# A change to a kernel

A Trainium2 kernel in Tile. Each change is traced through the code before it is run; then its result is given, and at the end why.

## The inputs

From the reference program:

~~~python
D_MODEL = 1024
BATCH = 1
SEQ = 256
DEPTH = 2
N_HEADS = 16
N_KV_HEADS = 4
HEAD_DIM = D_MODEL // N_HEADS
GROUP = N_HEADS // N_KV_HEADS
QKV_DIM = (N_HEADS + 2 * N_KV_HEADS) * HEAD_DIM
ROT_DIM = HEAD_DIM // 4
ROPE_THETA = 500000.0
MOBA_BLOCK = 256
MOBA_TOPK = 3
MOBA_QCHUNK = 16
SWA_WINDOW = 128
D_FF = 3584
N_EXPERTS = 8
TOP_K = 2
PLE_DIM = 256
LN_EPS = 1e-5
N_EVEN = (DEPTH + 1) // 2
N_ODD = DEPTH // 2
kernel_name = "moba_swa_sink_deepnorm_moe_hybrid"
_drawn_inputs = setup_inputs
def setup_inputs(seed: int = 0) -> dict:
    key = jax.random.key(seed)
    ks = jax.random.split(key, 20)
    f32 = jnp.float32
    beta = (8.0 * DEPTH) ** -0.25
    def nrm(k, shape, fan_in, scale=1.0):
        return jax.random.normal(k, shape, f32) * (scale * fan_in ** -0.5)
    x = jax.random.normal(ks[0], (BATCH, SEQ, D_MODEL), f32)
    p = jax.random.normal(ks[1], (DEPTH, BATCH, SEQ, PLE_DIM), f32)
    positions = jnp.broadcast_to(jnp.arange(SEQ, dtype=jnp.int32)[None, :], (BATCH, SEQ))
    w_qkv = nrm(ks[2], (DEPTH, D_MODEL, QKV_DIM), D_MODEL)
    w_o = nrm(ks[3], (DEPTH, N_HEADS * HEAD_DIM, D_MODEL), N_HEADS * HEAD_DIM, beta)
    ln_mix_g = 1.0 + 0.05 * jax.random.normal(ks[4], (DEPTH, D_MODEL), f32)
    ln_mix_b = 0.02 * jax.random.normal(ks[5], (DEPTH, D_MODEL), f32)
    ln_ffn_g = 1.0 + 0.05 * jax.random.normal(ks[6], (DEPTH, D_MODEL), f32)
    ln_ffn_b = 0.02 * jax.random.normal(ks[7], (DEPTH, D_MODEL), f32)
    sinks = 0.5 * jax.random.normal(ks[8], (N_ODD, N_HEADS), f32)
    w_ffn_gate = nrm(ks[9], (N_EVEN, D_MODEL, D_FF), D_MODEL)
    w_ffn_up = nrm(ks[10], (N_EVEN, D_MODEL, D_FF), D_MODEL)
    w_ffn_down = nrm(ks[11], (N_EVEN, D_FF, D_MODEL), D_FF, beta)
    w_router = nrm(ks[12], (N_ODD, D_MODEL, N_EXPERTS), D_MODEL)
    w_exp_gate = nrm(ks[13], (N_ODD, N_EXPERTS, D_MODEL, D_FF), D_MODEL)
    w_exp_up = nrm(ks[14], (N_ODD, N_EXPERTS, D_MODEL, D_FF), D_MODEL)
    w_exp_down = nrm(ks[15], (N_ODD, N_EXPERTS, D_FF, D_MODEL), D_FF, beta)
    w_ple_proj = nrm(ks[16], (DEPTH, PLE_DIM, D_MODEL), PLE_DIM, 0.5)
    w_ple_gate = nrm(ks[17], (DEPTH, D_MODEL, D_MODEL), D_MODEL)
    return {"x": x, "p": p, "positions": positions, "w_qkv": w_qkv, "w_o": w_o,
            "ln_mix_g": ln_mix_g, "ln_mix_b": ln_mix_b, "ln_ffn_g": ln_ffn_g, "ln_ffn_b": ln_ffn_b,
            "sinks": sinks, "w_ffn_gate": w_ffn_gate, "w_ffn_up": w_ffn_up, "w_ffn_down": w_ffn_down,
            "w_router": w_router, "w_exp_gate": w_exp_gate, "w_exp_up": w_exp_up, "w_exp_down": w_exp_down,
            "w_ple_proj": w_ple_proj, "w_ple_gate": w_ple_gate}
def setup_inputs(seed=0):
    import zlib
    import numpy as np
    out = dict(_drawn_inputs(seed))
    spreads = {}
    factors = {'sinks': 8.0}
    for name, (base, spread) in spreads.items():
        noise = np.random.default_rng([zlib.crc32(name.encode()), seed]).standard_normal(out[name].shape)
        drawn = base * np.exp(spread * noise) if base else spread * noise
        out[name] = __import__('jax').numpy.asarray(drawn.astype(out[name].dtype))
    for name, factor in factors.items():
        out[name] = (out[name] * factor).astype(out[name].dtype)
    return out
~~~

## The kernel

This version passes the check below. Parts that the changes do not touch are left out, as marked.

~~~python
import math
from contextlib import ExitStack, contextmanager
import numpy as np
import concourse.bass as bass
import concourse.tile as tile
from concourse import mybir
from concourse._compat import with_exitstack
from concourse.masks import make_identity
F32 = mybir.dt.float32
F32R = mybir.dt.float32r
BF16 = mybir.dt.bfloat16
I32 = mybir.dt.int32
# ... lines 13 to 17 left out
P = 128
D = 1024
S = 256
NT = S // P
KD = D // P
NH, NKV, DH = 16, 4, 64
NQ = NH * DH
NK = NKV * DH
QKV = NQ + 2 * NK
# ... lines 27 to 29 left out
DFF = 3584
NE = 8
PLE = 256
DEPTH = 2
EPS = 1e-5
ALPHA = (2.0 * DEPTH) ** 0.25
NEG = -1e30
# ... lines 37 to 67 stand in the diff
    const = ctx.enter_context(tc.tile_pool(name="const", bufs=1))
    act = ctx.enter_context(tc.tile_pool(name="act", bufs=1))
    wraw = ctx.enter_context(tc.tile_pool(name="wraw", bufs=1))
    whl = ctx.enter_context(tc.tile_pool(name="whl", bufs=1))
    ps = ctx.enter_context(tc.tile_pool(name="ps", bufs=1, space=PSUM))
    def acc_bank(name):
        return ps.tile([P, CB], F32, tag="acc", bufs=4, name=name)
    def gu_bank(name):
        return ps.tile([P, CB], F32, tag="gu", bufs=2, name=name)
    def tr_bank(name):
        return ps.tile([P, CB], F32, tag="tr", bufs=2, name=name)
# ... lines 79 to 113 stand in the diff
        pool, tag, size = ring_slot("hl")
        hi = pool.tile([P, 2048], F32R, tag=tag + "hi", bufs=size, name=f"hi_{name}")
        lo = pool.tile([P, 2048], F32R, tag=tag + "lo", bufs=size, name=f"lo_{name}")
        n = nk * cols
        pieces = [slice(i * piece, (i + 1) * piece) for i in range(n // piece)]
# ... lines 119 to 137 stand in the diff
        nc.tensor.matmul(o, xl, wh, start=False, stop=stop)
    def split_psum(hi, lo, src):
        nc.scalar.activation(hi, src, AF.Copy)
        nc.vector.tensor_tensor(lo, src, hi.bitcast(F32), op=ALU.subtract)
    @contextmanager
    def in_order(engines=("PE", "DVE", "Activation", "Pool")):
# ... lines 144 to 146 left out
        for e in engines:
            last = None
            for ins in traced[start:]:
                if ins.engine == getattr(mybir.EngineType, e):
                    if last is not None:
                        tc.add_manual_dep(ins, last.name, mybir.DependencyInfo(
# ... lines 153 to 155 left out
    for t in range(NT):
        x.append(act.tile([P, D], F32, tag=f"x{t}", name=f"x_in{t}"))
# ... lines 158 to 186 left out
    def rope_tables():
# ... lines 188 to 208 left out
        src = ang
        for n, cc in ((kh, c1), (kl, c1), (kh, c2), (kl, c2), (kk, c3)):
            nc.vector.scalar_tensor_tensor(r, n, -cc, src, op0=ALU.mult, op1=ALU.add)
            src = r
# ... lines 213 to 215 left out
        nc.vector.tensor_scalar(sinn[:, :, 0, :], sinn[:, :, 1, :], -1.0, None, op0=ALU.mult)
        nc.vector.tensor_scalar(kk, r, -1.0, None, op0=ALU.mult)
        nc.vector.tensor_tensor(kk, kk, r, op=ALU.max)
        nc.vector.tensor_scalar(kk, kk, -1.0, math.pi / 2, op0=ALU.mult, op1=ALU.add)
        nc.scalar.activation(cosd[:, :, 0, :], kk, AF.Sin)
        nc.vector.tensor_copy(cosd[:, :, 1, :], cosd[:, :, 0, :])
    def transposed(xt, t, name, bank=None):
        hi, lo = x_parts(t, name)
        for h in range(2):
            transpose_half(xt, hi, lo, h, (bank or tr_bank)(f"pt_{name}{t}{h}"))
        return hi, lo
    def x_parts(t, name):
        return [act.tile([P, KD, P], F32R, tag=f"xT{s}", bufs=2, name=f"xT{s}_{name}{t}") for s in "hl"]
    def transpose_half(xt, hi, lo, h, pt):
        for k in range(4):
            nc.tensor.transpose(pt[:, k * P:(k + 1) * P], xt[:, (4 * h + k) * P:(4 * h + k + 1) * P], ident)
# ... lines 232 to 242 stand in the diff
    def ln_stats(st, z, c):
        nc.vector.bn_stats(st[:, c, :], z[:, c * CB:(c + 1) * CB])
    def ln_scale(st, mv):
        nc.vector.bn_aggr(mv[:, 0:2], st.rearrange("p a b -> p (a b)"))
        nc.vector.tensor_scalar(mv[:, 2:3], mv[:, 1:2], EPS, None, op0=ALU.add)
        nc.gpsimd.tensor_tensor(mv[:, 3:4], mv[:, 2:3], mhalf, op=ALU.pow)
    def ln_center(z, xo, mv, lg, cs):
        nc.vector.scalar_tensor_tensor(xo[:, cs], z[:, cs], mv[:, 0:1], lg[:, cs], op0=ALU.subtract, op1=ALU.mult)
    def ln_shift(xo, mv, lb, cs):
        nc.vector.scalar_tensor_tensor(xo[:, cs], xo[:, cs], mv[:, 3:4], lb[:, cs], op0=ALU.mult, op1=ALU.add)
    halves = [slice(c * CB, (c + 1) * CB) for c in range(2)]
    def layer_norm(z, lg, lb, xo, t):
        st, mv = ln_tiles(t)
        for c in range(2):
            ln_stats(st, z, c)
        ln_scale(st, mv)
        for cs in halves:
            ln_center(z, xo, mv, lg, cs)
            ln_shift(xo, mv, lb, cs)
    def new_x(t, name):
        return act.tile([P, D], F32, tag=f"x{t}", name=f"{name}{t}")
    def ple_operands(i):
# ... lines 265 to 267 left out
        for t in range(NT):
            pt = tr_bank(f"plt{i}{t}")
# ... lines 270 to 273 left out
    def ple_proj(i, pT, unit):
        wh, wl = unit
        pj = {}
        for t in range(NT):
            for c in range(2):
                b = acc_bank(f"pj{i}{t}{c}")
                for k in range(2):
                    cs = slice(c * CB, (c + 1) * CB)
# ... lines 282 to 286 left out
    def mixer(i, x, xT, rest=None):
        odd = i % 2 == 1
        with tc.tile_pool(name=f"mix{i}", bufs=1, reuse_waits="tile") as mp:
            wq, wo = a["w_qkv"], a["w_o"]
            kT = []
            for h in range(2):
                b = xring.tile([P, 2, 2, 2, S], F32R, tag="xraw", bufs=2, name=f"kT{h}")
                kT.append((b[:, 0], b[:, 1]))
            kzb = xring.tile([P, 2048], F32, tag="xhi", bufs=1, name="kz")
# ... lines 296 to 298 left out
            qTb = xring.tile([P, NT, 2, 4, P], F32R, tag="xlo", bufs=1, name="qT")
            v = mp.tile([P, NT, NK], F32, name="v")
            for t in range(NT):
                nc.gpsimd.memset(kz[t], 0.0)
            if odd:
                sk = mp.tile([P, NH], F32, name="sk")
# ... lines 305 to 311 stand in the diff
                    wh, wl = us[k // 4]
                    mm3(b, xT[t][0][:, k, :], xT[t][1][:, k, :], wh[:, k % 4, :], wl[:, k % 4, :],
                        k == 0, k == KD - 1)
                return b
            def rope(xv, nh, t, name):
                tmp = rtmp[:, t]
                r = xv[:, :, 0:ROT].rearrange("p h (a d) -> p h a d", a=2)
                for s in range(2):
                    nc.vector.tensor_tensor(
                        tmp[:, :nh, s, :], r[:, :, 1 - s, :],
                        sinn[:, t, None, s, :].to_broadcast([P, nh, HALF]), op=ALU.mult)
                for s in range(2):
                    nc.vector.tensor_tensor(
                        r[:, :, s, :], r[:, :, s, :],
                        cosd[:, t, None, s, :].to_broadcast([P, nh, HALF]), op=ALU.mult)
                nc.vector.tensor_tensor(r, r, tmp[:, :nh], op=ALU.add)
            def keys(t, kv):
                nc.vector.tensor_copy(kz[t][:, :, DH:2 * DH], kv[:, 0:NK].rearrange("p (g d) -> p g d", g=NKV))
                nc.scalar.activation(v[:, t, :], kv[:, NK:2 * NK], AF.Copy)
                rope(kz[t][:, :, DH:2 * DH], NKV, t, "k")
            def key_parts(h):
                kTh, kTl = kT[h]
                for t in range(NT):
                    pt = tr_bank(f"kt{i}{h}{t}")
                    for gg in range(2):
                        for b in range(2):
                            c0 = DH if b == 0 else 0
                            nc.tensor.transpose(pt[:, (2 * gg + b) * P:(2 * gg + b + 1) * P],
                                                kz[t][:, 2 * h + gg, c0:c0 + P], ident)
# ... lines 341 to 349 stand in the diff
                rope(q, 8, t, "q")
                qTh, qTl = qTb[:, t, 0], qTb[:, t, 1]
                pt = tr_bank(f"qt{i}{h}{t}")
                for pr in range(4):
                    nc.tensor.transpose(pt[:, pr * P:(pr + 1) * P],
                                        q[:, 2 * pr:2 * pr + 2, :].rearrange("p h d -> p (h d)"), ident)
                split_psum(qTh, qTl, pt.rearrange("p (k t) -> p k t", k=4))
                qT[h, t] = qTh, qTl
            def scores(h, t, bank, pool):
                nkey = (t + 1) * P
                hb = CB // nkey
                qTh, qTl = qT[h, t]
                kTh, kTl = kT[h]
                sb = pool(f"s{i}{h}{t}{bank}")
                mask = m_own if t == 0 else m_two[i].rearrange("p a k -> p (a k)")
                npair = hb // 2
                for pp in range(npair):
                    pr = bank * npair + pp
                    g = pr // 2
                    o = sb[:, pp * 2 * nkey:(pp + 1) * 2 * nkey].rearrange("p (b k) -> p b k", b=2)
                    nc.tensor.matmul(o, qTh[:, pr, :], kTh[:, g, :, 0:nkey], start=pp == 0, stop=False)
                    nc.tensor.matmul(o, qTh[:, pr, :], kTl[:, g, :, 0:nkey], start=False, stop=False)
                    nc.tensor.matmul(o, qTl[:, pr, :], kTh[:, g, :, 0:nkey], start=False, stop=False)
                nc.tensor.matmul(sb, identb, mask[:, None, :].to_broadcast([P, hb, nkey]), start=False, stop=True)
                h0 = h * 8 + bank * hb
                s3 = sb.rearrange("p (h k) -> p h k", h=hb)
                sm = mp.tile([P, 3, 4], F32, tag="sm", bufs=4, name="sm")
                nm, su, rs = sm[:, 0, :hb], sm[:, 1, :hb], sm[:, 2, :hb]
                nc.vector.tensor_reduce(nm, s3, axis=AX.X, op=ALU.max, negate=True)
                if odd:
                    es = mp.tile([P, 4], F32, tag="es", bufs=4, name="es")
# ... lines 381 to 387 stand in the diff
                if odd:
                    nc.vector.tensor_tensor(su, su, es[:, :hb], op=ALU.add)
                nc.vector.reciprocal(rs, su)
                for hh in range(hb):
                    nc.vector.tensor_scalar(pm[:, hh * nkey:(hh + 1) * nkey], pm[:, hh * nkey:(hh + 1) * nkey],
                                            rs[:, hh:hh + 1], None, op0=ALU.mult)
                pt = tr_bank(f"pt{i}{h}{t}{bank}")
# ... lines 395 to 405 stand in the diff
                    for kt in range(t + 1):
                        for b in range(2):
                            hl = 2 * pr + b
                            bank, hh = hl // hb, hl % hb
                            g = (h * 8 + hl) // 4
                            nc.tensor.matmul(ob[b * DH:(b + 1) * DH, pr * P:(pr + 1) * P],
                                             v[:, kt, g * DH:(g + 1) * DH], PT[h, t, bank][:, hh * (t + 1) + kt, :],
                                             start=kt == 0, stop=kt == t)
                split_psum(aTs[t][0][:, 4 * h:4 * h + 4, :], aTs[t][1][:, 4 * h:4 * h + 4, :],
                           ob.rearrange("p (k t) -> p k t", k=4))
            def attend(h, t, pools):
                n = 2 * (t + 1)
                for bank in range(n):
                    scores(h, t, bank, pools[bank])
                values(h, t)
            warm = mp.tile([P, 1], F32, name="warm")
            nc.scalar.activation(warm, mhalf, AF.Exp)
            kvu = q_units(2)
            if rest:
                rest()
            q0u = q_units(0)
            for t in range(NT):
# ... lines 428 to 436 stand in the diff
            for t in range(NT):
                queries(0, t, qb[t])
            key_parts(1)
            pT = ple_operands(i)
            attend(0, 0, [acc_bank] * 2)
# ... lines 442 to 445 left out
            pj = ple_proj(i, pT, pp)
            attend(1, 0, [gu_bank] * 2)
            attend(1, 1, [gu_bank, gu_bank, acc_bank, acc_bank])
            xo, xT = [], []
            for t in range(NT):
                ob = [acc_bank(f"ob{i}{t}{c}") for c in range(2)]
                for h in range(2):
                    for c in range(2):
                        wh, wl = us[h, c]
                        for k in range(4):
                            mm3(ob[c], aTs[t][0][:, 4 * h + k, :], aTs[t][1][:, 4 * h + k, :],
                                wh[:, k, :], wl[:, k, :], h == 0 and k == 0, h == 1 and k == 3)
                z = residual(x, ob, t)
                xn = new_x(t, "xm")
                layer_norm(z, lg, lb, xn, t)
                xo.append(xn)
                xT.append(transposed(xn, t, f"b{i}"))
# ... lines 463 to 469 stand in the diff
            us[m] = [w_unit(src, h * 4 * P, 4, DFF, f * CB, CB, f"{m}{name}{f}{h}", piece=piece) for h in range(2)]
        order = [(m, n) for m in "gu" for n in range(len(toks))]
        if by_token:
            order.sort(key=lambda v: v[1])
        sg, hs = {}, {}
        for m, n in order:
            xh, xl = toks[n]
            b = gu_bank(f"{m}{name}{f}{n}")
            for k in range(KD):
                wh, wl = us[m][k // 4]
                mm3(b, xh[:, k, :], xl[:, k, :], wh[:, k % 4, :], wl[:, k % 4, :], k == 0, k == KD - 1)
            if m == "g":
                sg[n] = hb["sg"][(f + n) % 2]
                nc.scalar.activation(sg[n], b, AF.Silu)
            else:
                hs[n] = hb["h"][(f + n) % 2]
                nc.vector.tensor_tensor(hs[n], b, sg[n], op=ALU.mult)
        return hs
    def h_parts(fp, hv, name, bufs=2):
        pt = tr_bank(f"ht{name}")
        for j in range(4):
            nc.tensor.transpose(pt[:, j * P:(j + 1) * P], hv[:, j * P:(j + 1) * P], ident)
        return h_split(fp, pt, bufs)
    def h_split(fp, pt, bufs):
        hh = fp.tile([P, 4, P], F32R, tag="hTh", bufs=bufs, name="hTh")
        hl = fp.tile([P, 4, P], F32R, tag="hTl", bufs=bufs, name="hTl")
        split_psum(hh, hl, pt.rearrange("p (k t) -> p k t", k=4))
        return hh, hl
    def down_units(wd, off, f, name):
        src = dram(wd, off, [[1, 1]])
        return [w_unit(src, f * CB + h * 2 * P, 2, D, 0, D, f"d{name}{f}{h}") for h in range(2)]
    def down(ob, parts, us, f):
        for k in range(4):
            for c in range(2):
                down_step(ob, parts, us, f, k, c)
    def down_step(ob, parts, us, f, k, c, by_col=False):
        hh, hl = parts
        if by_col:
            wh, wl = (v[:, k, :] for v in us[c])
        else:
            wh, wl = (v[:, k % 2, halves[c]] for v in us[k // 2])
        mm3(ob[c], hh[:, k, :], hl[:, k, :], wh, wl, f == 0 and k == 0, f == NFC - 1 and k == 3)
    def residual(x, ob, t):
        z = act.tile([P, D], F32, tag=f"z{t}", name=f"z{t}")
        for c in range(2):
            cs = slice(c * CB, (c + 1) * CB)
            nc.vector.scalar_tensor_tensor(z[:, cs], x[t][:, cs], ALPHA, ob[c], op0=ALU.mult, op1=ALU.add)
        return z
    def dense_ffn(i, x, xT):
        j = i // 2
# ... lines 520 to 526 stand in the diff
            for f in range(NFC):
                hs = gate_up(hb, a["w_ffn_gate"], a["w_ffn_up"], off, f, xT, f"f{i}", f in (0, NFC - 1))
                if prev is not None:
# ... lines 530 to 536 stand in the diff
                down(ob[t], prev[t], us, NFC - 1)
                z = residual(x, ob[t], t)
# ... lines 539 to 545 stand in the diff
    iota8 = const.tile([P, NE], F32, name="iota8")
    nc.gpsimd.iota(iota8, pattern=[[1, NE]], base=0, channel_multiplier=0, allow_small_or_imprecise_dtypes=True)
    before = const.tile([P, P], BF16, name="before")
    nc.gpsimd.memset(before, 1.0)
    nc.gpsimd.affine_select(before, before, pattern=[[1, P]], compare_op=ALU.is_gt, fill=0.0,
# ... lines 551 to 553 left out
    def router_parts(j):
        wr = const.tile([P, KD, NE], F32, name="wr")
        nc.sync.dma_start(wr, a["w_router"][j].rearrange("(k p) e -> p k e", p=P))
        wrh = const.tile([P, KD, NE], F32R, name="wrh")
        wrl = const.tile([P, KD, NE], F32R, name="wrl")
        nc.scalar.activation(wrh, wr, AF.Copy)
        nc.vector.tensor_tensor(wrl, wr, wrh.bitcast(F32), op=ALU.subtract)
        return wrh, wrl
    def route(i, xT, rp, wrh, wrl):
# ... lines 563 to 578 left out
        for t in range(NT):
# ... lines 580 to 592 left out
            oh = rp.tile([P, 2, NE], F32, name=f"oh{t}")
# ... lines 594 to 600 left out
            gates.append(g)
            selb.append(sb)
            pp = tr_bank(f"pp{t}")
            nc.tensor.matmul(pp[:, :NE], before, sb, start=True, stop=t == 0)
            if t == 1:
                nc.tensor.matmul(pp[:, :NE], ones, selb[0], start=False, stop=True)
            p1 = rp.tile([P, NE], F32, name=f"p1{t}")
            nc.vector.scalar_tensor_tensor(p1, pp[:, :NE], 1.0, sb, op0=ALU.add, op1=ALU.mult)
            pos1.append(p1)
        pc = tr_bank("cnt")
        for t in range(NT):
            nc.tensor.matmul(pc[:, :NE], ones, selb[t], start=t == 0, stop=t == NT - 1)
        most = rp.tile([P, 1], F32, name="most")
        nc.vector.tensor_reduce(most, pc[:, :NE], axis=AX.X, op=ALU.max)
        mosti = rp.tile([P, 1], I32, name="mosti")
        nc.vector.tensor_copy(mosti, most)
# ... lines 617 to 634 stand in the diff
                return b
            def h_buffers():
                got = {}
                for t, n in enumerate(("sg", "h")):
                    b = act.tile([P, 2, CB], F32, tag=f"x{t}", name=n)
                    got[n] = [b[:, 0, :], b[:, 1, :]]
                return got
            gb = [first_gate(0)]
# ... lines 643 to 656 stand in the diff
            def first_chunk(e0):
                xh, xl, _, pe = e0
                g = acc_bank("sgg")
                for t in range(NT):
                    nc.tensor.matmul(g, pe[t].bitcast(F32), hb["sg"][t], start=t == 0, stop=t == NT - 1)
                nc.scalar.activation(hb["h"][1], g, AF.Copy)
                b = gu_bank("ue00")
                gate_mm(b, (xh, xl), first_u, range(KD))
                nc.vector.tensor_tensor(hb["h"][0], b, hb["h"][1], op=ALU.mult)
                return [hb["h"][0]]
            def gather(fp, e, p1):
                pe = []
                for t in range(NT):
                    q = fp.tile([P, C], F32R, tag=f"pe{t}", bufs=2, name=f"pe{t}")
                    nc.vector.tensor_scalar(q, iota1, p1[t][:, e:e + 1], None, op0=ALU.is_equal)
                    pe.append(q)
                out2 = []
                for s in range(2):
                    g = act.tile([P, KD, P], F32R, tag=("xTh", "xTl")[s], bufs=2, name=f"xe{s}_{e}")
                    for h in range(2):
                        pg = tr_bank(f"pg{e}{s}{h}")
                        for k in range(4):
                            ks = slice((4 * h + k) * P, (4 * h + k + 1) * P)
                            for t in range(NT):
                                nc.tensor.matmul(pg[:, k * C:(k + 1) * C], xs[t][s][:, ks], pe[t],
                                                 start=t == 0, stop=t == NT - 1)
                        dst = g[:, 4 * h:4 * h + 4, :].rearrange("p k t -> p (k t)")
                        if s == 0:
                            nc.scalar.activation(dst, pg, AF.Copy)
                        else:
                            nc.vector.tensor_copy(dst, pg)
                    out2.append(g)
                pt = tr_bank(f"ppt{e}")
                for t in range(NT):
                    nc.tensor.transpose(pt[:, t * P:(t + 1) * P], pe[t].bitcast(F32), ident)
                peT = fp.tile([P, NT, P], F32R, tag="peT", bufs=2, name="peT")
                nc.scalar.activation(peT.rearrange("p a b -> p (a b)"), pt[:, :NT * P], AF.Copy)
                return out2[0], out2[1], peT, pe
            def scatter_parts(fp, ob, c):
                oh = fp.tile([P, CB], F32R, tag="oh", bufs=1, name="oh")
                ol = fp.tile([P, CB], F32R, tag="ol", bufs=1, name="ol")
                split_psum(oh, ol, ob[c])
                return oh, ol
            def scatter_mm(sp, peT, parts, t):
                for n, o in enumerate(parts):
                    nc.tensor.matmul(sp, peT[:, t, :], o, start=n == 0, stop=n == 1)
            def scatter_add(sp, e, peT, parts, c, t):
                scatter_mm(sp, peT, parts, t)
                scatter_sum(sp, e, c, t)
            def scatter_sum(sp, e, c, t):
                nc.vector.scalar_tensor_tensor(y[t][:, halves[c]], sp, gates[t][:, e:e + 1], y[t][:, halves[c]],
                                               op0=ALU.mult, op1=ALU.add)
            def scatter(fp, e, ob, peT):
                for c in range(2):
                    parts = scatter_parts(fp, ob, c)
                    for t in range(NT):
                        scatter_add(tr_bank(f"sp{e}{c}{t}"), e, peT, parts, c, t)
            def experts(fp, p1, name, first=None):
                got = {0: gather(fp, 0, p1)}
                prev = None
                pend = None
                def finish(prev):
                    pe, pf, parts, ob = prev
                    us = down_units(a["w_exp_down"], (j * NE + pe) * D * DFF, pf, f"{name}{pe}")
                    down(ob, parts, us, pf)
                    return (pe, ob) if pf == NFC - 1 else None
                for e in range(NE):
                    xh, xl = got[e][:2]
                    off = (j * NE + e) * D * DFF
                    ob = [acc_bank(f"eo{name}{e}{c}") for c in range(2)]
                    for f in range(NFC):
                        ready = first is not None and e == 0 and f == 0
# ... lines 729 to 736 stand in the diff
                        if prev is not None:
                            pend = finish(prev)
                        parts = h_parts(fp, hs[0], f"{name}{e}{f}")
                        prev = (e, f, parts, ob)
                        if f == 3 and e + 1 < NE:
                            got[e + 1] = gather(fp, e + 1, p1)
                if first is not None:
                    return prev[2], prev[3], got[NE - 1][2]
                pend = finish(prev)
                scatter(fp, pend[0], pend[1], got[pend[0]][2])
            def ending(parts, ob, peT, oparts, xo, sig):
# ... lines 748 to 758 stand in the diff
                    for k in range(4):
                        down_step(ob, parts, us, f, k, 0, True)
                    turn["hl"] = 0
                    us.append(w_split(raws[1]))
                    pg = [w_parts(r, CB) for r in raws[2:5]]
                    o0 = oparts(ob, 0)
                    high, low = [p[1] for p in pg], [p[2] for p in pg]
                    for n in range(4):
                        high[0](n)
                    low[0](0)
                    for k in range(2):
                        down_step(ob, parts, us, f, k, 1, True)
                    scatter_add(sp[0][0], e, peT, o0, 0, 0)
                    scatter_mm(sp[1][0], peT, o0, 1)
                    low[0](1)
                    for k in range(2, 4):
                        down_step(ob, parts, us, f, k, 1, True)
                    o1 = oparts(ob, 1)
                    ln_stats(st0, y[0], 0)
# ... lines 778 to 792 stand in the diff
                        ln_shift(xo[0], mv0, lb, cs)
                    scatter_sum(sp[1][0], e, 0, 1)
                    transpose_half(xo[0], *xh[0], 0, tr_bank("c00"))
                    scatter_sum(sp[1][1], e, 1, 1)
                    transpose_half(xo[0], *xh[0], 1, tr_bank("c01"))
                    turn["hl"] = 1
                    pg.append(w_parts(raws[5], CB))
                    units = [p[0] for p in pg]
                    for n in range(4):
# ... lines 802 to 808 stand in the diff
                    b = [acc_bank(f"pl{c}") for c in range(2)]
                    gate_mm(b[0], xh[0], units[:2], range(KD))
                    s = gate_sigmoid(b[0], sig(0, 0))
                    gate_mm(b[1], xh[0], units[2:], range(5))
                    for cs in halves:
                        ln_center(y[1], xo[1], mv1, lg, cs)
                    for cs in halves:
                        ln_shift(xo[1], mv1, lb, cs)
                    for h in range(2):
                        transpose_half(xo[1], *xh[1], h, gu_bank(f"c1{h}"))
                    gate_mm(b[1], xh[0], units[2:], range(5, KD))
# ... lines 820 to 844 stand in the diff
                        q = fp.tile([P, NE], F32, name=f"pos2{t}")
# ... lines 846 to 853 stand in the diff
    def gate_mm(b, xT, units, ks):
        xh, xl = xT
        for u in range(2):
            steps = [k for k in ks if k // 4 == u]
            wh, wl = units[u]
            for k in steps:
                nc.tensor.matmul(b, xh[:, k, :], wh[:, k % 4, :], start=k == 0, stop=False)
                nc.tensor.matmul(b, xh[:, k, :], wl[:, k % 4, :], start=False, stop=False)
            for k in steps:
                nc.tensor.matmul(b, xl[:, k, :], wh[:, k % 4, :], start=False, stop=k == KD - 1)
# ... lines 864 to 866 left out
    def gate_out(x, t, cs, s, pj, emit):
        nc.vector.tensor_tensor(s, s, pj, op=ALU.mult)
        nc.vector.tensor_tensor(x[t][:, cs], s, x[t][:, cs], op=ALU.add)
        if emit:
            nc.sync.dma_start(out[0, t * P:(t + 1) * P, cs], x[t][:, cs])
    def ple_token(x, t, xT, pj, us, sig, emit):
        for c in range(2):
            s = sig(t, c)
            parts = 2 if emit and (t, c) == (NT - 1, 1) else 1
            n = CB // parts
            for m in range(parts):
                b = acc_bank(f"pg{t}{c}{m}")[:, :n]
                cs = slice(m * n, (m + 1) * n)
# ... lines 880 to 887 left out
    for i in range(DEPTH):
# ... lines 889 to 894 left out
        else:
            x = dense_ffn(i, x, xT)
            us = [w_unit(*b) for b in ple_gate_blocks(i)]
            xT = [transposed(x[t], t, f"c{i}") for t in range(NT)]
            for t in range(NT):
                ple_token(x, t, xT[t], pj, us, lambda t, c: act.tile([P, CB], F32, tag=f"z{t}", name="sig"), False)
# ... lines 901 to 918 left out
~~~

## The check

Each version is built for the chip and then run in the instruction-level simulator with its race detector on. The run must end, and the outputs must be finite and agree with the reference within bounds. A version can fail by a data race, a semaphore race, a deadlock, NaN or inf, wrong values, a read of memory that it has not written, or a refusal by the build. The simulator fills memory that was never written with NaN and refuses most reads of bytes that still belong to an earlier tile. Tile gives a tile its slot at its first write; tiles of one tag take their slots in the order in which the code first writes them, while other ready work may be reordered; a deadlock over slots is found when the kernel is built.

## Change 1, to the kernel above

~~~diff
--- before.py
+++ after.py
@@ -37,31 +37,10 @@
 CB = 512
 NFC = DFF // CB
 C = 128
-RAW, HL = 3, 4
-PIECE = 1024
-Q_PIECE = 512
-WO_PIECE = 1024
-PM = 2
-MOWN = False
-FFN3 = True
-HTB = 2
-KEEP = False
-POOL = False
-OWN_FIRST = False
-LAZY = True
-XLO = "v"
-FP = 512
-SGC = True
-NB = 1
-PRE = "vvv"
-POST = "gvgv"
-LP = 512
-LP2 = 512
-TF = True
-def ENG(nc, e):
-    return {"v": nc.vector, "g": nc.gpsimd}[e]
-ACT_PT = True
-FP2 = 1024
+XHL = True
+Z = False
+L = False
+DLX = False
 @with_exitstack
 def trunk(ctx: ExitStack, tc: tile.TileContext, a: dict, out: bass.AP):
     nc = tc.nc
@@ -79,35 +58,30 @@
     def dram(t, offset, ap):
         return bass.AP(tensor=t.tensor, offset=t.offset + offset, ap=ap)
     xring = ctx.enter_context(tc.tile_pool(name="xring", bufs=1))
-    standing = (wraw, "raw", RAW, whl, "", HL)
-    second = (xring, "xraw", 2, xring, "x", 1)
-    rings = [standing]
-    turn = {"raw": 0, "hl": 0}
+    standing = [(wraw, "raw", 3)], [(whl, "", 4)]
+    second = [(xring, "xraw", 2)], [(xring, "x", 1)]
+    rings = {}
+    turn = {}
+    def use_rings(raw, hl):
+        rings["raw"], rings["hl"] = raw, hl
+        turn["raw"] = turn["hl"] = 0
     def ring_slot(kind):
-        n = turn[kind]
+        k = turn[kind] % sum(z[2] for z in rings[kind])
         turn[kind] += 1
-        sizes = [r[:3] if kind == "raw" else r[3:] for r in rings]
-        if kind == "hl" and OWN_FIRST:
-            sizes.reverse()
-        k = n % sum(z[2] for z in sizes)
-        for z in sizes:
+        for z in rings[kind]:
             if k < z[2]:
                 return z
             k -= z[2]
-    def use_rings(*r):
-        rings[:] = r
-        turn["raw"] = turn["hl"] = 0
-    def keep(ins):
-        return tc.keep_in_program_order(ins) if KEEP else ins
+    use_rings(*standing)
     def w_load(src, row0, nk, width, col0, cols, name, parts=1):
         pool, tag, size = ring_slot("raw")
         raw = pool.tile([P, 2048], F32, tag=tag, bufs=size, name=f"raw_{name}")
         m = nk // parts
         for i in range(parts):
-            keep(nc.sync.dma_start(
+            nc.sync.dma_start(
                 raw[:, i * m * cols:(i + 1) * m * cols].rearrange("p (k c) -> p k c", c=cols),
                 dram(src, (row0 + i * m * P) * width + col0, [[width, P], [P * width, m], [1, cols]]),
-            ))
+            )
         return raw, nk, cols, name
     def w_parts(loaded, piece):
         raw, nk, cols, name = loaded
@@ -119,19 +93,19 @@
         def high(i):
             cs = pieces[i]
             nc.scalar.activation(hi[:, cs], raw[:, cs], AF.Copy)
-        def low(i, on=nc.vector):
+        def low(i):
             cs = pieces[i]
-            on.tensor_tensor(lo[:, cs], raw[:, cs], hi[:, cs].bitcast(F32), op=ALU.subtract)
+            nc.vector.tensor_tensor(lo[:, cs], raw[:, cs], hi[:, cs].bitcast(F32), op=ALU.subtract)
         return (hi[:, :n].rearrange("p (k c) -> p k c", c=cols),
                 lo[:, :n].rearrange("p (k c) -> p k c", c=cols)), high, low
-    def w_split(loaded, piece=PIECE, on=None):
+    def w_split(loaded, piece=1024):
         unit, high, low = w_parts(loaded, piece)
         for i in range(loaded[1] * loaded[2] // piece):
             high(i)
-            low(i, on or nc.vector)
+            low(i)
         return unit
-    def w_unit(*args, parts=1, piece=PIECE, on=None):
-        return w_split(w_load(*args, parts=parts), piece, on)
+    def w_unit(*args, piece=1024):
+        return w_split(w_load(*args), piece)
     def mm3(o, xh, xl, wh, wl, start, stop):
         nc.tensor.matmul(o, xh, wh, start=start, stop=False)
         nc.tensor.matmul(o, xh, wl, start=False, stop=False)
@@ -232,11 +206,10 @@
         v = pt.rearrange("p (k t) -> p k t", k=4)
         split_psum(hi[:, 4 * h:4 * h + 4, :], lo[:, 4 * h:4 * h + 4, :], v)
     def ln_params(g, b, i):
-        lg = act.tile([P, D], F32, tag="lng", name="lng")
-        lb = act.tile([P, D], F32, tag="lnb", name="lnb")
-        nc.sync.dma_start(lg, dram(g, i * D, [[0, P], [1, D]]))
-        nc.sync.dma_start(lb, dram(b, i * D, [[0, P], [1, D]]))
-        return lg, lb
+        ln = act.tile([P, 2, D], F32, tag="ln", name="ln")
+        for m, v in enumerate((g, b)):
+            nc.sync.dma_start(ln[:, m], dram(v, i * D, [[0, P], [1, D]]))
+        return ln[:, 0], ln[:, 1]
     def ln_tiles(t):
         return (act.tile([P, 2, nc.vector.BN_STATS_DIM], F32, tag=f"st{t}", name="st"),
                 act.tile([P, 4], F32, tag=f"mv{t}", name="mv"))
@@ -305,7 +278,7 @@
                 nc.sync.dma_start(sk, dram(a["sinks"], (i // 2) * NH, [[0, P], [1, NH]]))
             def q_units(j):
                 src = dram(wq, i * D * QKV, [[1, 1]])
-                return [w_unit(src, h * 4 * P, 4, QKV, j * CB, CB, f"qkv{i}{j}{h}", piece=Q_PIECE) for h in range(2)]
+                return [w_unit(src, h * 4 * P, 4, QKV, j * CB, CB, f"qkv{i}{j}{h}", piece=512) for h in range(2)]
             def project(j, us, t):
                 b = gu_bank(f"qkv{i}{j}{t}")
                 for k in range(KD):
@@ -341,9 +314,6 @@
                     split_psum(kTh[:, :, :, t * P:(t + 1) * P], kTl[:, :, :, t * P:(t + 1) * P],
                                pt.rearrange("p (g b t) -> p g b t", g=2, b=2))
             aTs, qT, PT = {}, {}, {}
-            if not LAZY:
-                for t in range(NT):
-                    aTs[t] = [mp.tile([P, KD, P], F32R, name=f"aT{s}{t}") for s in "hl"]
             def queries(h, t, bank):
                 q = mp.tile([P, 8, DH], F32, tag="q", bufs=2, name="q")
                 nc.scalar.activation(q.rearrange("p h d -> p (h d)"), bank, AF.Copy, scale=DH ** -0.5)
@@ -381,7 +351,7 @@
                     nc.vector.scalar_tensor_tensor(nm, sk[:, h0:h0 + hb], -1.0, nm, op0=ALU.mult, op1=ALU.min)
                     nc.vector.tensor_tensor(es[:, :hb], sk[:, h0:h0 + hb], nm, op=ALU.add)
                     nc.scalar.activation(es[:, :hb], es[:, :hb], AF.Exp)
-                pm = mp.tile([P, CB], F32, tag="pm", bufs=PM, name="pm")
+                pm = mp.tile([P, CB], F32, tag="pm", bufs=2, name="pm")
                 for hh in range(hb):
                     nc.scalar.activation(pm[:, hh * nkey:(hh + 1) * nkey], s3[:, hh, :], AF.Exp,
                                          bias=nm[:, hh:hh + 1], accum_out=su[:, hh:hh + 1])
@@ -395,11 +365,11 @@
                 for b in range(4):
                     nc.tensor.transpose(pt[:, b * P:(b + 1) * P], pm[:, b * P:(b + 1) * P], ident)
                 w = mp.tile([P, 4, P], F32, tag="pT", bufs=4, name="pT")
-                (nc.scalar.copy if bank % 2 or ACT_PT else nc.vector.tensor_copy)(w.rearrange("p b t -> p (b t)"), pt)
+                nc.scalar.copy(w.rearrange("p b t -> p (b t)"), pt)
                 PT[h, t, bank] = w
             def values(h, t):
                 hb = CB // ((t + 1) * P)
-                if LAZY and h == 0:
+                if h == 0:
                     aTs[t] = [mp.tile([P, KD, P], F32R, name=f"aT{s}{t}") for s in "hl"]
                 ob = tr_bank(f"o{i}{h}{t}")
                 for pr in range(4):
@@ -428,9 +398,9 @@
                 keys(t, project(2, kvu, t))
             qb = [project(0, q0u, t) for t in range(NT)]
             q1u = q_units(1)
-            pp = w_unit(dram(a["w_ple_proj"], i * PLE * D, [[1, 1]]), 0, 2, D, 0, D, f"pp{i}", piece=WO_PIECE)
+            pp = w_unit(dram(a["w_ple_proj"], i * PLE * D, [[1, 1]]), 0, 2, D, 0, D, f"pp{i}")
             src = dram(wo, i * D * D, [[1, 1]])
-            us = {(h, c): w_unit(src, h * 4 * P, 4, D, c * CB, CB, f"wo{i}{h}{c}", piece=WO_PIECE)
+            us = {(h, c): w_unit(src, h * 4 * P, 4, D, c * CB, CB, f"wo{i}{h}{c}")
                   for h in range(2) for c in range(2)}
             lg, lb = ln_params(a["ln_mix_g"], a["ln_mix_b"], i)
             key_parts(0)
@@ -463,7 +433,7 @@
         return xo, xT, pj
     def buffers(fp):
         return {k: [fp.tile([P, CB], F32, name=f"{k}{n}") for n in range(2)] for k in ("sg", "h")}
-    def gate_up(hb, wg, wu, off, f, toks, name, by_token=False, piece=PIECE):
+    def gate_up(hb, wg, wu, off, f, toks, name, by_token=False, piece=1024):
         us = {}
         for m, w in (("g", wg), ("u", wu)):
             src = dram(w, off, [[1, 1]])
@@ -520,7 +490,7 @@
         off = j * D * DFF
         lg, lb = ln_params(a["ln_ffn_g"], a["ln_ffn_b"], i)
         with tc.tile_pool(name=f"ffn{i}", bufs=1, reuse_waits="tile") as fp:
-            use_rings(standing, second, *([(fp, "yraw", 0, fp, "y", 1)] if FFN3 else []))
+            use_rings(standing[0] + second[0], standing[1] + second[1] + [(fp, "y", 1)])
             hb = buffers(fp)
             ob = [[acc_bank(f"fo{i}{t}{c}") for c in range(2)] for t in range(NT)]
             prev = None
@@ -530,7 +500,7 @@
                     us = down_units(a["w_ffn_down"], off, f - 1, f"f{i}")
                     for t in range(NT):
                         down(ob[t], prev[t], us, f - 1)
-                prev = [h_parts(fp, hs[t], f"{i}{f}{t}", HTB) for t in range(NT)]
+                prev = [h_parts(fp, hs[t], f"{i}{f}{t}") for t in range(NT)]
             us = down_units(a["w_ffn_down"], off, NFC - 1, f"f{i}")
             xo = []
             for t in range(NT):
@@ -539,7 +509,7 @@
                 xn = new_x(t, "xf")
                 layer_norm(z, lg, lb, xn, t)
                 xo.append(xn)
-            use_rings(standing)
+            use_rings(*standing)
         return xo
     iota1 = const.tile([P, C], F32, name="iota1")
     nc.gpsimd.iota(iota1, pattern=[[1, C]], base=1, channel_multiplier=0, allow_small_or_imprecise_dtypes=True)
@@ -617,18 +587,15 @@
         return gates, pos1, mosti
     def moe(i, x, xT, router, pj):
         j = i // 2
-        y = [act.tile([P, D], F32, tag=f"z{t}", name=f"y{t}") for t in range(NT)]
+        y = x
         with tc.tile_pool(name=f"route{i}", bufs=1, reuse_waits="tile") as rp:
-            use_rings(standing, second)
-            if MOWN:
-                turn["hl"] = HL
-            if MOWN:
-                turn["hl"] = HL
+            use_rings(standing[0] + second[0] + ([(rp, "zraw", 1)] if Z else []) + ([(act, "ln", 1)] if L else [])
+                      + ([] if XHL else [(xring, "xhi", 1), (xring, "xlo", 1)]), standing[1] + (second[1] if XHL else []))
             off = j * NE * D * DFF
             first = {m: [w_load(dram(w, off, [[1, 1]]), h * 4 * P, 4, DFF, 0, CB, f"{m}e00{h}") for h in range(2)]
                      for m, w in (("g", a["w_exp_gate"]), ("u", a["w_exp_up"]))}
-            us0 = [w_split(v, FP) for v in first["g"]]
-            first_u = [w_split(v, FP) for v in first["u"]]
+            us0 = [w_split(v, 512) for v in first["g"]]
+            first_u = [w_split(v, 512) for v in first["u"]]
             def first_gate(t):
                 b = gu_bank(f"ge00{t}")
                 gate_mm(b, xT[t], us0, range(KD))
@@ -643,14 +610,13 @@
             gates, pos1, most = route(i, xT, rp, *router)
             xs = []
             for t in range(NT):
-                hi = rp.tile([P, D], F32R, name=f"xhi{t}")
-                lo = rp.tile([P, D], F32R, name=f"xlo{t}")
+                hi, lo = ((rp if t == 0 else act).tile([P, D], F32R, tag=f"z{n}", name=f"x{n}{t}") for n in range(2))
                 nc.scalar.activation(hi, x[t], AF.Copy)
-                (nc.vector if XLO == "v" else nc.gpsimd).tensor_tensor(lo, x[t], hi.bitcast(F32), op=ALU.subtract)
+                nc.vector.tensor_tensor(lo, x[t], hi.bitcast(F32), op=ALU.subtract)
                 xs.append((hi, lo))
             gb.append(first_gate(1))
             for t in range(NT):
-                nc.scalar.mul(y[t], x[t], ALPHA)
+                nc.scalar.mul(x[t], x[t], ALPHA)
             hb = h_buffers()
             for t in range(NT):
                 nc.scalar.activation(hb["sg"][t], gb[t], AF.Silu)
@@ -729,8 +695,7 @@
                         if ready:
                             hs = first(got[0])
                         else:
-                            hs = gate_up(hb, a["w_exp_gate"], a["w_exp_up"], off, f, [(xh, xl)], f"{name}{e}",
-                                         piece=FP2 if first is not None and e == 0 and f == 1 else PIECE)
+                            hs = gate_up(hb, a["w_exp_gate"], a["w_exp_up"], off, f, [(xh, xl)], f"{name}{e}")
                         if pend is not None:
                             scatter(fp, pend[0], pend[1], got[pend[0]][2])
                             pend = None
@@ -748,11 +713,16 @@
                 e, f = NE - 1, NFC - 1
                 src = dram(a["w_exp_down"], (j * NE + e) * D * DFF, [[1, 1]])
                 blocks = [(src, f * CB, 4, D, c * CB, CB, f"dl{c}") for c in range(2)]
-                raws = [w_load(*b, parts=n) for b, n in zip(blocks + ple_gate_blocks(i), (1, 2, 1, 1, 1, 1))]
+                turn["raw"] = 0
+                raws = [w_load(*b, parts=n) for b, n in zip(blocks, (1, 2))]
+                lg, lb = ln_params(a["ln_ffn_g"], a["ln_ffn_b"], i)
+                pgb = ple_gate_blocks(i)
+                raws += [w_load(*b) for b in pgb[:3]]
+                turn["raw"] = 0
+                raws.append(w_load(*pgb[3]))
                 (st0, mv0), (st1, mv1) = (ln_tiles(t) for t in range(NT))
                 xh = [x_parts(t, f"c{i}") for t in range(NT)]
                 sp = [[tr_bank(f"sl0{c}") for c in range(2)], [gu_bank(f"sl1{c}") for c in range(2)]]
-                pool = nc.gpsimd if POOL else nc.vector
                 with in_order():
                     turn["hl"] = 1
                     us = [w_split(raws[0])]
@@ -778,15 +748,15 @@
                     scatter_add(sp[0][1], e, peT, o1, 1, 0)
                     scatter_mm(sp[1][1], peT, o1, 1)
                     ln_stats(st0, y[0], 1)
-                    low[0](2, pool)
-                    low[0](3, pool)
+                    low[0](2)
+                    low[0](3)
                     for m in (1, 2):
                         for n in range(4):
                             high[m](n)
-                    low[1](0, pool)
+                    low[1](0)
                     ln_scale(st0, mv0)
                     for n in range(1, 4):
-                        low[1](n, pool)
+                        low[1](n)
                     for cs in halves:
                         ln_center(y[0], xo[0], mv0, lg, cs)
                     for cs in halves:
@@ -802,7 +772,7 @@
                         pg[3][1](n)
                     for n in range(4):
                         low[2](n)
-                        pg[3][2](n, pool)
+                        pg[3][2](n)
                     for c in range(2):
                         ln_stats(st1, y[1], c)
                     ln_scale(st1, mv1)
@@ -820,25 +790,21 @@
                     gate_out(xo, 0, halves[0], s, pj[0, 0], True)
                     gate_out(xo, 0, halves[1], gate_sigmoid(b[1], sig(0, 1)), pj[0, 1], True)
                     ple_token(xo, 1, xh[1], pj, units, sig, True)
-                return units
-            def finish(us, sig):
-                xo = []
+                return units, lg, lb
+            def finish(us, lg, lb, xo, sig):
                 for t in range(NT):
-                    xn = new_x(t, "xf")
-                    layer_norm(y[t], lg, lb, xn, t)
-                    xo.append(xn)
+                    layer_norm(y[t], lg, lb, xo[t], t)
                 for t in range(NT):
                     ple_token(xo, t, transposed(xo[t], t, f"c{i}"), pj, us, sig, True)
-            lg, lb = ln_params(a["ln_ffn_g"], a["ln_ffn_b"], i)
             with tc.tile_pool(name=f"moe{i}", bufs=1, reuse_waits="tile") as fp:
                 def sig(t, c):
                     return fp.tile([P, CB], F32, tag=("oh", "ol")[c], bufs=1, name="sig")
                 parts, ob, peT = experts(fp, pos1, "e", first_chunk)
-                xo = [new_x(t, "xf") for t in range(NT)]
+                xo = rp.tile([P, NT, D], F32, tag="zraw", bufs=1, name="xf")
+                xo = [xo[:, t] for t in range(NT)]
                 us = ending(parts, ob, peT, lambda *v: scatter_parts(fp, *v), xo, sig)
                 with tc.If(nc.values_load(most[0:1, 0:1], min_val=0, max_val=S) > C):
-                    use_rings(second)
-                    turn["raw"] = turn["hl"] = 0
+                    use_rings(*second)
                     hb = h_buffers()
                     pos2 = []
                     for t in range(NT):
@@ -846,8 +812,8 @@
                         nc.vector.tensor_scalar(q, pos1[t], float(C), None, op0=ALU.subtract)
                         pos2.append(q)
                     experts(fp, pos2, "m")
-                    finish(us, sig)
-            use_rings(standing)
+                    finish(*us, xo, sig)
+            use_rings(*standing)
     def ple_gate_blocks(i):
         src = dram(a["w_ple_gate"], i * D * D, [[1, 1]])
         return [(src, h * 4 * P, 4, D, c * CB, CB, f"pg{i}{c}{h}") for c in range(2) for h in range(2)]
~~~

### Trace

1. The hunks, in the diff's order.
- Constants: the old switches and `ENG` go; `XHL = True`, `Z = False`, `L = False`, `DLX = False` arrive.
- Rings: `standing` and `second` become pairs of lists (raw, hl); `use_rings(raw, hl)` sets both and resets `turn`. `keep` goes.
- `w_parts`, `w_split`, `w_unit`: the engine argument `on` goes, so every `low` runs on VectorE.
- `ln_params`: one `[P, 2, D]` tile, tag "ln", replaces "lng" and "lnb".
- Mixer: constants are inlined (512, 1024, 2 buffers); `aTs` stays lazy and the copy of `pT` stays on ScalarE.
- `dense_ffn`: ring calls in the new form, `HTB` inlined.
- `moe`, start: `y = x` replaces two tiles of tags z0 and z1; ring call rewritten.
- `moe`, `xs`: token 0 in `rp`, token 1 in `act`, tags z0 and z1. The scaling becomes `nc.scalar.mul(x[t], x[t], ALPHA)`.
- `experts`: `piece` for the second chunk returns to its default, 1024.
- `ending`: raw turns are reset, the `ln_params` load moves in, `pool` becomes VectorE, and lg and lb are returned.
- `finish` and the tail: `xo` is one `rp` tile, tag "zraw", `[P, NT, D]`; `finish` takes `lg, lb, xo`.

2. Rings. In the dense layer the raw list is 3 + 2 slots and the hl list is 4 + 1 + 1, the last being `(fp, "y", 1)`. The old third entry, `(fp, "yraw", 0, fp, "y", 1)`, had zero raw slots, so the counts agree. `ring_slot` takes `k = turn[kind] % 5` for raw: 0, 1, 2 land in `wraw`; 3 and 4 subtract 3 and land in `xraw`. For hl in the moe, `% 5`: 0 to 3 in `whl`, 4 in `xring` as "xhi" and "xlo". With `Z` and `L` False and `XHL` True, the moe adds nothing to these lists. `OWN_FIRST` was False, so no order changes. `use_rings(*second)` unpacks a pair of lists. The arithmetic closes.

3. Does any printed line still use a deleted name? `w_split(v, 512)`, `w_load(*b, parts=n)` and `w_unit(*b)` in the dense branch all match the new signatures. `low[0](2)` and `pg[3][2](n)` drop the second argument, as `low(i)` now requires. Lines 880 to 887 and 901 to 918 are left out and cannot be searched; no printed line shows a stale name.

4. `ln_params`. Two `[P, 1024]` fp32 tiles of 4 KiB per partition become one of 8 KiB. Each half is written whole by its own DMA, and `ln[:, 0]` is a `[P, D]` view sliced as `lg[:, cs]`. Bytes unchanged, all written before use. Closed by `nc.sync.dma_start(ln[:, m], ...)`.

5. Space in `moe`. `rp` held two tokens of `xhi` and `xlo`, 16 KiB; it now holds token 0's pair, 8 KiB, plus "zraw", 2 × 1024 × 4 = 8 KiB. `act` puts token 1's pair in z0 and z1, each 4 KiB, the size `residual` already gives those tags. No growth.

6. Tags z0 and z1. Who held them before? `residual` in the mixer wrote `z`, whose last readers are `ln_center` calls that produce `xm`. Those stand before `nc.scalar.activation(hi, x[t], AF.Copy)` in the code and need nothing from it. The slots come free, and nothing later in the printed moe asks for a z tag. That suspicion closes.

7. `y = x`. Which slot holds `x`? The mixer makes `xn = new_x(t, "xm")`, and `new_x` is `act.tile([P, D], F32, tag=f"x{t}", ...)`. `act` is opened with `bufs=1` and no `bufs` is given, so tags x0 and x1 have one slot each. The call of `moe` is left out, but every printed maker of token tensors ahead of the moe (`x_in`, `xm`, dense `xf`) uses tag `x{t}`, so `x[0]` occupies x0 and `x[1]` occupies x1.

8. Who else uses those tags within the moe? `h_buffers` lies between two hunks and is unchanged: for t = 0, n = "sg" it makes `act.tile([P, 2, CB], F32, tag=f"x{t}", name=n)`, tag x0, 2 × 512 × 4 = 4 KiB; for t = 1, n = "h", tag x1. The hunk headers agree: old 634 maps to new 601 and old 643 to new 610, so the nine-line step has no edit hidden in it.

9. The old order. `x` was last read by `nc.scalar.mul(y[t], x[t], ALPHA)`, with `y` in z0 and z1. After that the old x tiles had no accessor, were released, and `hb` could take x0 and x1.

10. The new order by hand.
- `nc.scalar.mul(x[0], x[0], ALPHA)` and the same for `x[1]`: legal elementwise in-place ScalarE operations.
- `hb = h_buffers()`: two symbolic tiles, no slot yet.
- `nc.scalar.activation(hb["sg"][0], gb[0], AF.Silu)`: the first write of "sg", so it needs the x0 slot.
- The x0 slot belongs to `xm0`, that is `y[0]`. A tile's release depends on all its accessors.
- Later accessors of `y[0]`: `scatter_sum` reads and writes `y[t][:, halves[c]]` for every expert 0 to 7; then `ln_stats(st0, y[0], 0)`, `ln_center(y[0], ...)`; and `layer_norm(y[t], ...)` inside the If.

11. Can those accessors run before the Silu? For expert 0, `scatter_sum` needs `sp` from `scatter_mm`, which needs `ob`, which accumulates `down` for f = 0 to 6. The f = 0 part is `h_parts` of `hb["h"][0]`, made by `first_chunk`, whose matmul `nc.tensor.matmul(g, pe[t].bitcast(F32), hb["sg"][t], ...)` reads `hb["sg"]`. So Silu waits for the release of x0, the release waits for `scatter_sum` of `y[0]`, and `scatter_sum` waits for the Silu. The cycle needs no particular schedule.

12. Could another slot break it? `h_buffers` gives no `bufs`, so the tag has one. Reordering of ready work does not help, since each edge of step 11 is a data dependence or the single slot. The same holds for x1: `hb["h"][1]` is first written in `first_chunk`, while `y[1]` is still due for `scatter_sum(sp[1][0], e, 0, 1)`. The second `h_buffers` inside the If repeats the conflict, since `finish` reads `y[t]` after it.

13. Is the stale use instead caught as a read of another tile's bytes? That would need `hb` to be granted x0 while `y[0]` lives. The slot is granted only once free, so the scheduler has no slot to give, and the build finds the cycle.

14. The rest, briefly. In `ending`, raw turns run 0, 1, 2, 3, 4, and the reset gives `raws[5]` ring position 0, a `wraw` slot; `dl0` is consumed by `w_split(raws[0])` before `w_parts(raws[5], CB)` reads. `ln_params` there waits for the mixer's layer norm to finish with "ln". `xo` halves are written by `ln_center` before `ln_shift` and the transposes read them. No second fault appears.

15. Weighing. The rings, "ln", "zraw" and z tags hold up. The in-place `y = x` collides with the unchanged `h_buffers` on one-slot tags x0 and x1, and the wait is circular on every schedule. It should be met when the kernel is built, before any value is computed. Forecast: a deadlock over slots.

Verdict before the run: it deadlocks (chance of passing: 4 in 100).

### Result

The version deadlocked.

~~~text
DeadlockException: Deadlock detected!
Tile sg_4098 (needed by I-4100, InstActivation from kernel.py::622) is waiting for a slot of tag 'x0' of pool 'act' (bufs=1); all of that tag's slots are held by xm0_3763.
Tile raw_ue021_4354 (needed by I-4355, InstDMACopy from kernel.py::81) is waiting for a slot of tag 'xraw' of pool 'xring' (bufs=2); all of that tag's slots are held by raw_de000_4281, raw_de001_4289.
Tile hi_de001_4291 (needed by I-4293, InstActivation from kernel.py::95) is waiting for a slot of tag 'xhi' of pool 'xring' (bufs=1); all of that tag's slots are held by hi_ge010_4199.
Tile hi_ue011_4223 (needed by I-4225, InstActivation from kernel.py::95) is waiting for a slot of tag 'hi' of pool 'whl' (bufs=4); all of that tag's slots are held by hi_ge011_4207, hi_ue000_3904, hi_ue001_3914, hi_ue010_4215.
Tile pe0_5604 (needed by I-5605, InstTensorScalarPtr from kernel.py::637) is waiting for a slot of tag 'pe0' (without tag= or offset=, a tile's tag is its name) of pool 'moe1' (bufs=2); all of that tag's slots are held by pe0_4105, pe0_4596.
Tile pe1_5606 (needed by I-5607, InstTensorScalarPtr from kernel.py::637) is waiting for a slot of tag 'pe1' (without tag= or offset=, a tile's tag is its name) of pool 'moe1' (bufs=2); all of that tag's slots are held by pe1_4107, pe1_4598.
Tile ue00_4162 (needed by I-4163, InstMatmult from kernel.py::826) is waiting for a slot of tag 'gu' of pool 'ps' (bufs=2); all of that tag's slots are held by ge000_3924, ge001_4071.
Tile raw_ue020_4346 (needed by I-4347, InstDMACopy from kernel.py::81) is waiting for a slot of tag 'raw' of pool 'wraw' (bufs=3); all of that tag's slots are held by raw_ge020_4330, raw_ge021_4338, raw_ue011_4221.
If the tiles on a line above must be live at the same time, raise bufs= for their tag or give some of them another tag.
  line 881, in kernel: with tile.TileContext(nc) as tc:
~~~

## Trying a fix

Steps 10 to 12 found it: `sg_4098`, first written by I-4100, wants the one `x0` slot that `xm0_3763`, now `y[0]`, holds. The buffers and `xo` must share "zraw" in turn, with a fresh `xo` inside the If, because `hb` is made again there.

~~~diff
--- before.py
+++ after.py
@@ -602,9 +602,6 @@
                 return b
             def h_buffers():
-                got = {}
-                for t, n in enumerate(("sg", "h")):
-                    b = act.tile([P, 2, CB], F32, tag=f"x{t}", name=n)
-                    got[n] = [b[:, 0, :], b[:, 1, :]]
-                return got
+                b = rp.tile([P, 4, CB], F32, tag="zraw", bufs=1, name="hb")
+                return {"sg": [b[:, 0, :], b[:, 1, :]], "h": [b[:, 2, :], b[:, 3, :]]}
             gb = [first_gate(0)]
             gates, pos1, most = route(i, xT, rp, *router)
@@ -813,4 +810,6 @@
                         pos2.append(q)
                     experts(fp, pos2, "m")
+                    xo = rp.tile([P, NT, D], F32, tag="zraw", bufs=1, name="xf2")
+                    xo = [xo[:, t] for t in range(NT)]
                     finish(*us, xo, sig)
             use_rings(*standing)
~~~

The slot "zraw" passes from `hb` to `xo`, then inside the If to the second `hb` and the fresh `xo`; each owner's last reader stands before the next first write. `finish` rewrites all of `xo`, so old contents are not needed. Both shapes take 8 KiB, so the space total stays. What remains is a second fault in the ending or the rings that the first deadlock hid. Chance of passing: 83 in 100.

The patched version passed the check.

The pass confirms that "zraw" can serve `hb` and `xo` in turn, with `y = x` and the split of `xs` kept. The patch cures the fault for the check; the patched version was not run on a chip. It gives up the separate slots: "sg" and "h" are now freed together, and `xo` waits for both. The sharing is one choice and not a necessity, as the try's word "must" suggests: the deadlock asks only that the buffers do not wait for slots that `y` still holds. Moving "h" off x1 and the fresh `xo` inside the If were not tested alone. The If was built, but nothing printed shows whether the check's inputs enter it, so the pass need not have tested its values.

## Why change 1 failed

The deciding rule is that a tile is given its slot at its first write, and waits while the slots of its tag are held by tiles with accesses still to come. The message states the wait, and the data dependences of step 11 close the circle. Before the change, `y` had its own tiles in z0 and z1, so the old `x` ended at the scaling and left x0 and x1 to `h_buffers`.

On a chip. The build stops while the instructions are being ordered, so no program exists and nothing reaches a chip.

The trace in hindsight. The forecast was right, by the right cause. Steps 10 and 11 decided it, and they hold.

Step 7 rested on the left-out call of `moe` to place `x` in x0; the holder in the message settles it. Step 13's choice of a build-time cycle over a stale read is settled as well. The x1 conflict in step 12 is not named by the message. The code supports it, but no run shows it alone, since the patched version moves both buffers at once.

Step 14 found no second fault, and the pass of the patched version agrees with that for the rings, "ln" and the z tags, which it keeps as the change wrote them. Step 3's search for stale names in left-out lines is settled too for the lines that run, since the patched version was built and run.

To carry over. When a change aliases an accumulator to an earlier tile to save space, list every later tile of that tile's tag, also in unchanged lines, and check that a slot of the tag is free for each one that must be written before the accumulator's last access. A one-slot tag closes a circle when those accesses need results computed from the later tile.
